# Transformer layer with gated delta-rule attention, spatial gating and gated feed-forward

A Trainium2 kernel in raw Bass, and a series of changes to it. Each change is traced through the code, then its result is given.

Weights stream through a ring of four half-blocks: SP loads `raw`, ACT copies it to `whi`, DVE subtracts to get `wlo`, and PE multiplies both against split activations into `acc`, ordered by `raw_in`, `hi_done`, `lo_done` and `half_used`. Heads are processed in four groups, and while one group's projections run, the start of its own delta-rule work and the rest of the previous group's are threaded between the weight steps through the `START` and `FINISH` tables of PE, ACT and DVE. For each group Pool inverts 32-wide diagonal blocks, the result returns as `diagT` by DMA, and PE merges the blocks into full inverses with `merge32_a`, `merge32_b`, `merge64_a` and `merge64_b`. ACT and DVE move the partial results from PSUM into `p32`, `inv`, `invT` and `p64`, counted by `merge_out`, `merge_act` and `merge_dve`. Many SBUF buffers share one region at fixed offsets, so semaphore waits also order the reuse of bytes.

## The inputs

The reference program's inputs, by name, type and shape:

~~~text
x: float32 [1, 256, 2048]
p: float32 [1, 1, 256, 256]
norm_mix: float32 [1, 2048]
w_in: float32 [1, 2048, 14368]
gm_v_norm: float32 [1, 1024]
gm_w_s: float32 [1, 8, 128, 128]
gm_b_s: float32 [1, 8, 128]
dn_conv_w: float32 [1, 4, 6144]
dn_a_log: float32 [1, 16]
dn_dt_bias: float32 [1, 16]
dn_out_norm: float32 [1, 128]
w_branch_a: float32 [1, 1024, 2048]
w_branch_b: float32 [1, 2048, 2048]
w_out: float32 [1, 2048, 2048]
norm_ffn: float32 [1, 2048]
w_gate_up: float32 [1, 2048, 11264]
w_down: float32 [1, 5632, 2048]
ple_norm: float32 [1, 2048]
w_ple_gate: float32 [1, 2048, 2048]
w_ple_proj: float32 [1, 256, 2048]
norm_final: float32 [2048]
~~~

## The kernel

This version passes the check below. Parts that the changes do not touch are left out, as marked.

~~~python
import numpy as np
import concourse.bass as bass
from concourse import mybir
F32 = mybir.dt.float32
F32R = mybir.dt.float32r
ACT = mybir.ActivationFunctionType
ALU = mybir.AluOpType
ds = bass.ds
P = 128
SEQ = 256
D = 2048
TILES = SEQ // P
KD = D // P
HEADS = 16
GROUP = 4
NGROUPS = HEADS // GROUP
GM = 1024
GMT = GM // P
FF = 5632
KF = FF // P
PLE = 256
COLS = 512
HALF_K = 2
RING = 4
LEAD = 3
EPS = 1e-6
BIG = 1e30
HID = D // P // HALF_K
HGM = GM // P // HALF_K
HFF = KF // HALF_K
NB = D // COLS
FB = FF // COLS
BLK_U, BLK_V, BLK_Q, BLK_K, BLK_DV, BLK_Z, BLK_GA, BLK_GB = 0, 2, 4, 8, 12, 16, 20, 24
C_MIX, C_FFN, C_PLE, C_FIN, C_GMV, C_DNO, C_CONV = 0, 16, 32, 48, 64, 72, 73
NCOL = C_CONV + 4 * 48
PLAN = [("qkv", 4, 3 * HID, (2, 1)), ("uv", 1, 4 * HID, (2, 2)), ("z", 2, 2 * HID, (1, 1)),
# ... lines 37 to 44 left out
TOTAL = _h
def half_of(phase, i, n):
    return H0[phase] + PER[phase] * i + n
def use_of(phase, i, buf, n):
    base, per = U0[phase]
    return base[buf] + per[buf] * i + n
def build(nc, win, wba, wa, wb, wo, wgu, wd, wpg, wpp, xT_d, pT_d, cols_d, hv_d, gmw_d, gmb_d, out_d):
    scratch_m = nc.dram_tensor("inv_in", (8, 4, 32, 32), F32, kind="Internal").ap()
    scratch_x = nc.dram_tensor("inv_out", (8, 4, 8, 4, 32), F32, kind="Internal").ap()
    cursor = [(nc.sbuf_base + 63) // 64 * 64]
    def at(name, shape, dt, offset=None):
        size = int(np.prod(shape[1:])) * 4
        if offset is None:
            offset = cursor[0]
            cursor[0] += (size + 31) // 32 * 32
        return nc.alloc_sbuf_tensor_at(name, shape, dt, offset=offset)
    def sem(name):
        return nc.alloc_semaphore(name)
    raw = at("raw", [P, RING, HALF_K, COLS], F32)
    whi = at("whi", [P, RING, HALF_K, COLS], F32R)
    wlo = at("wlo", [P, RING, HALF_K, COLS], F32R)
    xT = at("xT", [P, KD, SEQ], F32)
    ahi = at("ahi", [P, KD, SEQ], F32R)
    alo = at("alo", [P, KD, SEQ], F32R)
    region = cursor[0]
    cursor[0] += 2 * KF * SEQ * 4
    def shared(name, shape, dt, kib):
        return at(name, shape, dt, offset=region + int(kib * 1024))
    oT = shared("oT", [P, HEADS, SEQ], F32, 0)
    conv = [shared(f"conv_{c}", [P, GROUP, SEQ], F32, 16 + 4 * n) for n, c in enumerate("qkv")]
# ... lines 75 to 77 left out
    ktail = shared("ktail", [P, GROUP, P], F32, 42)
    qdec = shared("qdec", [P, GROUP, P], F32, 44)
    negm = shared("negm", [P, 8, P], F32, 46)
    qkT = shared("qkT", [P, 8, P], F32, 50)
    inv = shared("inv", [P, 8, P], F32, 54)
    invT = shared("invT", [P, 8, P], F32, 58)
    blk_m = shared("blk_m", [P, 32, 32], F32, 62)
    blk_x = shared("blk_x", [P, 32, 8], F32, 66)
    blk_eye = shared("blk_eye", [P, 32, 8], F32, 67)
    blk_t = shared("blk_t", [P, 32, 8], F32, 68)
    blk_xT = shared("blk_xT", [P, 8, 32], F32, 69)
    diagT = shared("diagT", [P, 8, 32], F32, 70)
    diag = shared("diag", [P, 8, 32], F32, 73)
    vnew = shared("vnew", [P, 8, P], F32, 74)
    p32 = shared("p32", [P, 8, 32], F32, 78)
    p64 = shared("p64", [64, 8, 64], F32, 79)
    nwT = shared("nwT", [P, GROUP, P], F32, 81)
    state = shared("state", [P, GROUP, P], F32, 83)
    vg = shared("vg", [P, TILES, GM], F32, 16)
    uT = shared("uT", [P, GMT, SEQ], F32, 28)
    gmw = shared("gmw", [P, GMT, P], F32, 62)
    gmb = shared("gmb", [P, GMT, P], F32, 66)
    ytmp = shared("ytmp", [P, GMT, SEQ], F32, 16)
    wba_sb = shared("wba_sb", [P, KD, 48], F32, 62)
    g1 = shared("g1", [48, SEQ], F32, 71)
    g2 = shared("g2", [48, SEQ], F32, 72)
    praw = shared("praw", [P, PLE // P, SEQ], F32, 70)
    mask_m = shared("mask_m", [P, P], F32, 85)
    mask_q = shared("mask_q", [P, P], F32, 85.5)
    bg = shared("bg", [80, SEQ], F32, 86)
    ident = shared("ident", [P, P], F32, 87)
    yahi = shared("yahi", [P, GMT, SEQ], F32R, 72)
    yalo = shared("yalo", [P, GMT, SEQ], F32R, 80)
# ... lines 111 to 115 left out
    flo = shared("flo", [P, KF, SEQ], F32R, 44)
    pw = shared("pw", [P, KD, SEQ], F32, 0)
    cols = at("cols", [P, NCOL], F32)
    ones = at("ones", [P, P], F32)
    R = at("R", [P, SEQ], F32)
    Rt = at("Rt", [P, SEQ], F32)
    hv = at("hv", [48, 3], F32)
    tok = at("tok", [P, 5, TILES, HEADS], F32)
    selg = at("selg", [48, GROUP], F32)
    length = at("length", [P, 3, 8], F32)
    rcol = at("rcol", [P, TILES], F32)
    vsum = at("vsum", [P, 2, TILES], F32)
    vrms = at("vrms", [P, TILES], F32)
    sqsum = at("sqsum", [P, 2, SEQ], F32)
    t = [at(f"t{n}", [P, GROUP, SEQ], F32) for n in range(3)]
    pre_at = cursor[0]
    pre = at("pre", [P, GROUP, SEQ + 4], F32)
    phi = at("phi", [P, PLE // P, SEQ], F32R, offset=pre_at)
    plo = at("plo", [P, PLE // P, SEQ], F32R, offset=pre_at + 2048)
    acc = [nc.alloc_psum_tensor(f"acc{n}", [P, 2, COLS], F32) for n in range(2)]
    ps = [nc.alloc_psum_tensor(f"ps{n}", [P, 2, COLS], F32) for n in range(2)]
    psf = [x[:].rearrange("p a n -> p (a n)") for x in ps]
    def heads(flat, width):
        return flat.rearrange("p (h n) -> p h n", n=width)
    accv = [heads(a[:].rearrange("p a n -> p (a n)"), SEQ) for a in acc]
    psv = [heads(x, SEQ) for x in psf]
    psq = [heads(x, P) for x in psf]
    raw_in = [sem(f"raw_in{n}") for n in range(RING)]
    hi_done, lo_done, half_used = sem("hi_done"), sem("lo_done"), sem("half_used")
# ... lines 145 to 151 left out
    ba_dve, ba_act, tok_T, tok_done = sem("ba_dve"), sem("ba_act"), sem("tok_T"), sem("tok_done")
    tok_eg = sem("tok_eg")
    pre_done, conv_mac, conv_done, conv_silu = sem("pre_done"), sem("conv_mac"), sem("conv_done"), sem("conv_silu")
    convv_silu = sem("convv_silu")
    qk_sq, sel_done, g_out = sem("qk_sq"), sem("sel_done"), sem("g_out")
    qk_len, qk_mean, k_inv, k_rooted, k_diag_done, k_rows_out = (sem("qk_len"), sem("qk_mean"), sem("k_inv"), sem("k_rooted"),
                                                                 sem("k_diag_done"), sem("k_rows_out"))
    k_normed, diff_done, decay_done, qdec_done = sem("k_normed"), sem("diff_done"), sem("decay_done"), sem("qdec_done")
    gram_m_out, gram_q_out, negm_done, qkT_done = sem("gram_m_out"), sem("gram_q_out"), sem("negm_done"), sem("qkT_done")
    kT_out, vT_out, k_scaled, v_scaled = sem("kT_out"), sem("vT_out"), sem("k_scaled"), sem("v_scaled")
    m_stored, m_in, x_inv, x_stored, invT_placed, inv_zero = (sem("m_stored"), sem("m_in"), sem("x_inv"), sem("x_stored"),
                                                           sem("invT_placed"), sem("inv_zero"))
    merge_out, merge_act, merge_dve = sem("merge_out"), sem("merge_act"), sem("merge_dve")
    delta_out, delta_act, delta_dve = sem("delta_out"), sem("delta_act"), sem("delta_dve")
    o_len, o_mean, o_root, o_diag, o_rows, ps_free = (sem("o_len"), sem("o_mean"), sem("o_root"), sem("o_diag"), sem("o_rows"),
                                                      sem("ps_free"))
    o_gained, diagT_in, eye_made, diag_turned = sem("o_gained"), sem("diagT_in"), sem("eye_made"), sem("diag_turned")
    gm_masked, v_gelu, v_mean, v_root, v_normed = sem("gm_masked"), sem("v_gelu"), sem("v_mean"), sem("v_root"), sem("v_normed")
    u_scaled, u_gelu, sv_out, sv_biased, ya_dve, ya_hi, ya_lo = (sem("u_scaled"), sem("u_gelu"), sem("sv_out"), sem("sv_biased"),
                                                               sem("ya_dve"), sem("ya_hi"), sem("ya_lo"))
    z_scaled, z_silu, z_gated, yb_hi, yb_lo = sem("z_scaled"), sem("z_silu"), sem("z_gated"), sem("yb_hi"), sem("yb_lo")
    gate_scaled, gate_sig, mix_prod, mix_hi, mix_lo = sem("gate_scaled"), sem("gate_sig"), sem("mix_prod"), sem("mix_hi"), sem("mix_lo")
    res = [{k: sem(f"{k}{n}") for k in ("x", "sq", "gain", "added", "hi", "lo")} for n in range(2)]
    ff_scaled, ff_silu, ff_gate, ff_prod, ff_hi, ff_lo = (sem("ff_scaled"), sem("ff_silu"), sem("ff_gate"), sem("ff_prod"),
                                                        sem("ff_hi"), sem("ff_lo"))
    p_in, p_hi, p_lo, pw_done = sem("p_in"), sem("p_hi"), sem("p_lo"), sem("pw_done")
    ple_scaled, ple_sig, ple_prod, ple_x, ple_sq, ple_gain = (sem("ple_scaled"), sem("ple_sig"), sem("ple_prod"), sem("ple_x"),
                                                            sem("ple_sq"), sem("ple_gain"))
    out_dve, out_pool, stored = sem("out_dve"), sem("out_pool"), sem("stored")
    def load_half(sp, src, row, h, n):
        if not (isinstance(h, int) and h < RING):
            sp.wait_ge(lo_done, h - RING + 1)
        sp.dma_start(raw[:, n % RING], src[ds(row, P), :].rearrange("p (k n) -> p k n", k=HALF_K)).then_inc(raw_in[n % RING], 16)
    def split_hi(act, phase, i, n):
# ... lines 186 to 189 left out
        if not (isinstance(h, int) and h < RING):
            act.wait_ge(half_used, h - RING + 1)
        nc.scalar.activation(whi[:, s], raw[:, s], ACT.Copy).then_inc(hi_done, 1)
    def split_lo(dve, phase, i, n):
        h, s = half_of(phase, i, n + LEAD), (n + LEAD) % RING
        if isinstance(h, int) and h >= TOTAL:
            return
        dve.wait_ge(hi_done, h + 1)
        nc.vector.tensor_tensor(wlo[:, s], raw[:, s], whi[:, s].bitcast(F32), ALU.subtract).then_inc(lo_done, 1)
    def use_half(pe, phase, i, n, buf, first, last, kt0, xhi, xlo, rows=False):
        s = n % RING
        pe.wait_ge(lo_done, half_of(phase, i, n) + 1)
        for kt in range(HALF_K):
            k = kt0 + kt
            begin, end = first and kt == 0, last and kt == HALF_K - 1
            if rows:
                for m in range(TILES):
                    xh, xl = xhi[:, k, m * P:(m + 1) * P], xlo[:, k, m * P:(m + 1) * P]
                    o = acc[buf][:, m]
                    nc.tensor.matmul(o, xh, whi[:, s, kt], start=begin, stop=False, skip_group_check=True)
                    nc.tensor.matmul(o, xh, wlo[:, s, kt], start=False, stop=False, skip_group_check=True)
                    mm = nc.tensor.matmul(o, xl, whi[:, s, kt], start=False, stop=end, skip_group_check=True)
            else:
                for m in range(4):
                    o = accv[buf][:, m]
                    wh, wl = whi[:, s, kt, m * P:(m + 1) * P], wlo[:, s, kt, m * P:(m + 1) * P]
                    nc.tensor.matmul(o, wh, xhi[:, k], start=begin and m % 2 == 0, stop=False, skip_group_check=True)
                    nc.tensor.matmul(o, wh, xlo[:, k], start=False, stop=False, skip_group_check=True)
                    mm = nc.tensor.matmul(o, wl, xhi[:, k], start=False, stop=end, skip_group_check=True)
        mm.then_inc(half_used, 1)
    def acc_free(pe, phase, i, buf, n):
        u = use_of(phase, i, buf, n)
        if not (isinstance(u, int) and u == 0):
            pe.wait_ge(acc_read[buf], u)
    def acc_full(eng, phase, i, end):
        eng.wait_ge(half_used, half_of(phase, i, end))
    def carry_wait(eng):
        eng.sem_inc(waits_carried, 1)
    def bc(ap, n):
        return ap.unsqueeze(2).to_broadcast([ap.shape[0], ap.shape[1], n])
    def over(r, n):
        return r.unsqueeze(1).to_broadcast([r.shape[0], n, r.shape[1]])
    def piece(ap, j):
        return ap[:, 2 * j:2 * j + 2]
    def tiles(ap, blk, j):
        return ap[:, ds(4 * blk + 2 * j, 2)]
    with nc.Block() as block:
# ... lines 237 to 244 left out
            def w_in_block(phase, i, blk, n0, skip=0):
                for n in range(skip, HID):
                    load_half(sp, win, (blk * HID + n) * P, half_of(phase, i, n0 + n), n0 + n)
# ... lines 248 to 291 left out
        def _(pool):
            g = nc.gpsimd
            def chain(ins, value):
                ins.then_inc(pool_step, 1)
                pool.wait_ge(pool_step, value)
            g.memset(ones[:], 1.0).then_inc(consts_made, 1)
            chain(g.memset(ident[:], 0.0), 1)
            g.affine_select(out=ident[:], in_=ident[:], compare_op=ALU.not_equal, fill=1.0, base=0,
                            pattern=[[-1, P]], channel_multiplier=1).then_inc(consts_made, 1)
            chain(g.memset(mask_m[:], 0.0), 2)
# ... lines 302 to 308 left out
            chain(g.memset(sqsum[:], 0.0), 4)
            g.memset(inv[:], 0.0)
            g.memset(invT[:], 0.0).then_inc(inv_zero, 1)
            g.memset(blk_eye[:], 0.0).then_inc(eye_made, 1)
            pool.wait_ge(eye_made, 1)
            for q in range(4):
                g.memset(blk_eye[32 * q:32 * q + 32].rearrange("p i c -> p (i c)")[:, 8 * q:256:33], 1.0).then_inc(eye_made, 1)
                pool.wait_ge(eye_made, q + 2)
            for q in range(8):
                pool.wait_ge(x0_sq, q + 1)
# ... lines 319 to 323 left out
            INV_STEPS = 63
            def invert(d, v):
# ... lines 326 to 334 left out
                g.tensor_copy(blk_xT[:], blk_x[:].rearrange("p i c -> p c i")).then_inc(x_inv, 1)
                pool.wait_ge(diagT_in, 16 * (d + 1))
                carry_wait(pool)
                for a in range(4):
                    g.tensor_copy(invT[32 * a:32 * a + 32, :, 32 * a:32 * a + 32], diagT[32 * a:32 * a + 32]).then_inc(invT_placed, 1)
                    pool.wait_ge(invT_placed, 4 * d + a + 1)
                    carry_wait(pool)
            v0 = 4
            with pool.Fori(0, NGROUPS) as d:
                invert(d, v0 + d * INV_STEPS)
            v0 += NGROUPS * INV_STEPS
            pool.wait_ge(x_stored, 64 * NGROUPS)
            pool.dma_start(gmw[:], gmw_d).then_inc(gm_in, 16)
            pool.dma_start(gmb[:].rearrange("p g n -> p (g n)"), gmb_d.to_broadcast([P, GM])).then_inc(gm_in, 16)
            pool.wait_ge(merge_out, 4 * NGROUPS - 3)
            pool.wait_ge(diag_turned, NGROUPS)
            pool.dma_start(praw[:], pT_d).then_inc(p_in, 16)
            pool.wait_ge(gm_in, 32)
            g.affine_select(out=gmw[:], in_=gmw[:], compare_op=ALU.is_ge, fill=0.0, base=0,
                            pattern=[[0, GMT], [1, P]], channel_multiplier=-1).then_inc(gm_masked, 1)
            def residual(n):
                s = res[n]
                pool.wait_ge(sq_summed, n + 1)
                g.memset(sqsum[:], 0.0).then_inc(s["added"], 1)
                pool.wait_ge(s["added"], 1)
                with pool.Fori(0, 2) as i:
                    for q in range(4):
                        pool.wait_ge(s["sq"], 4 * i + q + 1)
# ... lines 363 to 393 left out
        def _(pe):
            mm = nc.tensor.matmul
            def gemm(phase, i, n0, halves, buf, use, xhi, xlo, rows=False, after=None):
                acc_free(pe, phase, i, buf, use)
                for n in range(halves):
                    use_half(pe, phase, i, n0 + n, buf, n == 0, n == halves - 1, HALF_K * n, xhi, xlo, rows)
                    if after and n in after:
                        after[n]()
            def sum_squares(n):
                for k in range(2):
                    last = mm(psf[0][:, 0:SEQ], ones[:], sqsum[:, k], start=(k == 0), stop=(k == 1))
                last.then_inc(sq_summed, 1)
            def beta_a():
# ... lines 407 to 421 left out
            def first_sum():
                pe.wait_ge(sq_added, 8)
                sum_squares(0)
            pe.wait_ge(consts_made, 6)
            def x_part(c):
                return lambda: pe.wait_ge(x0_lo, c + 1)
            x_part(0)()
            def tok_tile(ap, h, m):
                return ap[:, h, m * P:(m + 1) * P]
            def columns(src, n, signal):
                for h in range(GROUP):
                    for m in range(TILES):
                        c = 8 * n + 2 * h + m
                        last = mm(psf[0][:, c:c + 1], tok_tile(src, h, m), ones[:, 0:1], start=True, stop=True)
                last.then_inc(signal, 1)
            def rows(src, signal):
                for b in range(2):
                    last = mm(ps[0][:, b], ones[:], piece(src, b).rearrange("p h n -> p (h n)"), start=True, stop=True)
                last.then_inc(signal, 1)
            def k_columns(g):
                pe.wait_ge(qk_sq, 2 * g + 1)
                columns(t[1], 1, qk_len)
            def k_rows(g):
                pe.wait_ge(k_diag_done, g + 1)
                rows(t[1], k_rows_out)
            def q_columns(g):
                pe.wait_ge(qk_sq, 2 * g + 2)
                pe.wait_ge(negm_done, g + 1)
                columns(t[0], 0, qk_len)
            def grams(g):
                pe.wait_ge(ps_free, g + 1)
                pe.wait_ge(sel_done, g + 1)
                for h in range(GROUP):
                    last = mm(psv[1][:, h], selg[32:48, h:h + 1].to_broadcast([16, P]), bg[32:48, :], start=True, stop=True)
                last.then_inc(g_out, 1)
                pe.wait_ge(k_normed, g + 1)
                for m in range(TILES):
                    for h in range(GROUP):
                        last = mm(psq[0][:, 4 * m + h], tok_tile(kn, h, m), tok_tile(kn, h, m), start=True, stop=True)
                last.then_inc(gram_m_out, 1)
            def transpose_k(g):
                pe.wait_ge(diff_done, 2 * g + 2)
                for m in range(TILES):
                    for h in range(GROUP):
                        last = nc.tensor.transpose(psq[1][:, 4 * m + h], tok_tile(kn, h, m), ident[:])
                last.then_inc(kT_out, 1)
            def gram_q(g):
                pe.wait_ge(conv_silu, 2 * g + 2)
                pe.wait_ge(k_scaled, 2 * g + 2)
                for m in range(TILES):
                    for h in range(GROUP):
                        last = mm(psq[1][:, 4 * m + h], tok_tile(kn, h, m), tok_tile(conv[0], h, m), start=True, stop=True)
                last.then_inc(gram_q_out, 1)
            def q_gram_columns(g):
                gram_q(g)
                q_columns(g)
            def transpose_v(d):
                pe.wait_ge(convv_silu, d + 1)
                pe.wait_ge(qkT_done, d + 1)
                for m in range(TILES):
                    for h in range(GROUP):
                        last = nc.tensor.transpose(psq[1][:, 4 * m + h], tok_tile(conv[2], h, m), ident[:])
                last.then_inc(vT_out, 1)
            PAIRS = ((0, 32), (64, 96))
            def merge32_a(d):
                pe.wait_ge(diagT_in, 16 * (d + 1))
                pe.wait_ge(qk_mean, 2 * d + 2)
                carry_wait(pe)
                for a, (top, low) in enumerate(PAIRS):
                    for x in range(8):
                        last = mm(ps[0][top:top + 32, a, 32 * x:32 * x + 32], negm[low:low + 32, x, top:top + 32],
                                  diagT[low:low + 32, x], start=True, stop=True)
                last.then_inc(merge_out, 1)
            def merge32_b(d):
                pe.wait_ge(merge_act, 5 * d + 2)
                pe.wait_ge(diag_turned, d + 1)
                pe.wait_ge(v_scaled, 2 * d + 2)
                carry_wait(pe)
                for a, (top, low) in enumerate(PAIRS):
                    for x in range(8):
                        last = mm(ps[1][top:top + 32, a, 32 * x:32 * x + 32], diag[top:top + 32, x],
                                  p32[top:top + 32, x], start=True, stop=True)
                for x in range(8):
                    last = mm(ps[1][32:64, 0, 256 + 32 * x:288 + 32 * x], p32[0:32, x], diag[0:32, x], start=True, stop=True)
                last.then_inc(merge_out, 1)
            def merge64_a(d):
                pe.wait_ge(invT_placed, 4 * d + 4)
                pe.wait_ge(merge_dve, 4 * d + 2)
                pe.wait_ge(merge_act, 5 * d + 5)
                carry_wait(pe)
                for x in range(8):
                    last = mm(ps[0][0:64, 0, 64 * x:64 * x + 64], negm[64:128, x, 0:64], invT[64:128, x, 64:128], start=True, stop=True)
                last.then_inc(merge_out, 1)
            def merge64_b(d):
                pe.wait_ge(merge_dve, 4 * d + 3)
                carry_wait(pe)
                for x in range(8):
                    last = mm(ps[0][0:64, 1, 64 * x:64 * x + 64], inv[0:64, x, 0:64], p64[:, x], start=True, stop=True)
                last.then_inc(merge_out, 1)
            def first_tile(d):
                pe.wait_ge(merge_dve, 4 * d + 4)
                for h in range(GROUP):
                    last = mm(psq[1][:, h], invT[:, h], vbeta[:, h], start=True, stop=True)
                last.then_inc(delta_out, 1)
                for h in range(GROUP):
                    last = mm(psq[1][:, 4 + h], kbeg[:, h], invT[:, 4 + h], start=True, stop=True)
                last.then_inc(delta_out, 1)
            def carry(d):
                pe.wait_ge(delta_act, 3 * d + 1)
                for h in range(GROUP):
                    last = mm(psq[0][:, h], ktail[:, h], vnew[:, h], start=True, stop=True)
                last.then_inc(delta_out, 1)
            def second_tile(d):
                pe.wait_ge(delta_dve, 2 * d + 2)
                for h in range(GROUP):
                    mm(psq[0][:, 4 + h], invT[:, 4 + h], vbeta[:, 4 + h], start=True, stop=False)
                    last = mm(psq[0][:, 4 + h], nwT[:, h], state[:, h], start=False, stop=True)
                last.then_inc(delta_out, 1)
            def outputs(d):
                pe.wait_ge(delta_act, 3 * d + 2)
                pe.wait_ge(qdec_done, d + 1)
                for h in range(GROUP):
                    mm(psv[1][:, h, 0:P], vnew[:, h], qkT[:, h], start=True, stop=True)
                    mm(psv[1][:, h, P:SEQ], vnew[:, 4 + h], qkT[:, 4 + h], start=True, stop=False)
                    last = mm(psv[1][:, h, P:SEQ], state[:, h], qdec[:, h], start=False, stop=True)
                last.then_inc(delta_out, 1)
            def o_columns(d, g=None):
                pe.wait_ge(delta_act, 3 * d + 3)
                if g is not None:
                    pe.wait_ge(k_normed, g + 1)
                columns(t[2], 2, o_len)
            def o_row(d):
                pe.wait_ge(o_diag, d + 1)
                rows(t[2], o_rows)
            FINISH = {3: transpose_v, 5: merge32_a, 6: merge32_b, 7: merge64_a, 8: merge64_b, 9: first_tile, 10: carry,
                      11: second_tile, 12: outputs}
            START = {15: grams, 18: transpose_k, 22: q_gram_columns}
            def stages(d, g, n0):
                steps = {}
                def put(n, f, *a):
                    if n0 <= n < n0 + HID:
                        steps.setdefault(n - n0, []).append(lambda: f(*a))
                if d is not None:
                    for n, f in FINISH.items():
                        put(n, f, d)
                    put(13, o_columns, d, g)
# ... lines 568 to 586 left out
            def spatial():
                pe.wait_ge(v_normed, TILES)
                pe.wait_ge(gm_masked, 1)
                pe.wait_ge(ps_free, NGROUPS + 1)
                for x in range(GMT):
                    for m in range(TILES):
# ... lines 593 to 609 left out
            def operand_ready(done, last):
                return lambda: pe.wait_ge(done, last)
# ... lines 612 to 617 left out
            def next_sum(n):
                def f():
                    pe.wait_ge(res[n]["added"], 9)
                    sum_squares(n + 1)
                return f
# ... lines 623 to 645 left out
            for j in range(2):
                pe.wait_ge(ple_sq, 7 + j)
                for k in range(2):
                    last = mm(psf[0][:, 0:SEQ], ones[:], t[1][:, 2 * j + k], start=False, stop=(j == 1 and k == 1))
            last.then_inc(sq_summed, 1)
        @block.scalar
        def _(act):
            f = nc.scalar.activation
            def split(phase, i, a, b):
                for n in range(a, b):
                    split_hi(act, phase, i, n)
            def root(n):
                act.wait_ge(mean_inv, 2 * n + 2)
                f(R[:], Rt[:], ACT.Sqrt).then_inc(r_done, 1)
            def x_hi(c):
                act.wait_ge(x0_gain, c + 1)
                f(ahi[:, 4 * c:4 * c + 4], t[2 * (c % 2)][:], ACT.Copy).then_inc(x0_hi, 1)
            def x_square(q):
                act.wait_ge(x_in[q // 2], 16)
                if q >= 2:
                    act.wait_ge(sq_added, q - 1)
                f(piece(t[1], q % 2), xT[:, 2 * q:2 * q + 2], ACT.Square).then_inc(x0_sq, 1)
# ... lines 668 to 674 left out
            def silu_qk(c, p, g):
                act.wait_ge(conv_done, 12 * g + 4 * (p + 1))
                f(conv[c][:], conv[c][:], ACT.Silu).then_inc(conv_silu, 1)
                act.wait_ge(conv_silu, 2 * g + p + 1)
                f(t[c][:], conv[c][:], ACT.Square).then_inc(qk_sq, 1)
            def silu_k(g):
                silu_qk(1, 0, g)
            def silu_q(g):
                silu_qk(0, 1, g)
            def k_root(d):
                act.wait_ge(k_inv, d + 1)
                f(length[:, 1], length[:, 1], ACT.Sqrt).then_inc(k_rooted, 1)
            def g_exp(d):
                act.wait_ge(g_out, d + 1)
                f(vnew[:, 4:8], psv[1][:, :, P:SEQ], ACT.Exp).then_inc(decay_done, 1)
            def decay_m(d):
                act.wait_ge(diff_done, 2 * d + 1)
                f(negm[:], negm[:], ACT.Exp, scale=-1.0).then_inc(decay_done, 1)
            def decay_q(d):
                act.wait_ge(diff_done, 2 * d + 2)
                f(qkT[:], qkT[:], ACT.Exp).then_inc(decay_done, 1)
            def silu_v(d):
                act.wait_ge(conv_done, 12 * d + 12)
                f(conv[2][:], conv[2][:], ACT.Silu).then_inc(convv_silu, 1)
            def copy_p32(d):
                act.wait_ge(merge_out, 4 * d + 1)
                for a, top in enumerate((0, 64)):
                    f(p32[top:top + 32], heads(ps[0][top:top + 32, a, 0:256], 32), ACT.Copy).then_inc(merge_act, 1)
                act.wait_ge(diag_turned, d + 1)
                for a in range(2):
                    part = slice(32 * a, 32 * a + 32)
                    f(inv[part, :, part], diag[part], ACT.Copy).then_inc(merge_act, 1)
            def copy_inv(d):
                act.wait_ge(merge_out, 4 * d + 2)
                f(inv[32:64, :, 0:32], heads(ps[1][32:64, 0, 256:512], 32), ACT.Copy).then_inc(merge_act, 1)
            def copy_v0(d):
                act.wait_ge(delta_out, 5 * d + 1)
                f(vnew[:, 0:4], psq[1][:, 0:4], ACT.Copy).then_inc(delta_act, 1)
            def copy_v1(d):
                act.wait_ge(delta_out, 5 * d + 4)
                f(vnew[:, 4:8], psq[0][:, 4:8], ACT.Copy).then_inc(delta_act, 1)
            def square_o(d):
                act.wait_ge(delta_out, 5 * d + 5)
                f(t[2][:], psv[1], ACT.Square).then_inc(delta_act, 1)
            def o_rt(d):
                act.wait_ge(o_mean, 2 * d + 2)
                f(length[:, 2], length[:, 2], ACT.Sqrt).then_inc(o_root, 1)
            def store_m(g):
                act.wait_ge(negm_done, g + 1)
                carry_wait(act)
                for a in range(4):
                    act.dma_start(scratch_m[:, a].rearrange("x i j -> i x j"),
                                  negm[32 * a:32 * a + 32, :, 32 * a:32 * a + 32]).then_inc(m_stored, 16)
            def load_m(g):
                act.wait_ge(m_stored, 64 * (g + 1))
                carry_wait(act)
                for q in range(4):
                    act.dma_start(blk_m[32 * q:32 * q + 32].rearrange("p i j -> p (i j)"),
                                  scratch_m.rearrange("x a i j -> (x a) (i j)")).then_inc(m_in, 16)
# ... lines 734 to 739 left out
            def load_diag(d):
                act.wait_ge(x_stored, 64 * (d + 1))
                carry_wait(act)
                act.dma_start(diagT[:], scratch_x.rearrange("x a c q i -> (a c q) x i")).then_inc(diagT_in, 16)
            FINISH = {2: (silu_v,), 3: (store_x,), 4: (load_diag,), 6: (copy_p32,), 7: (copy_inv,), 10: (copy_v0,), 12: (copy_v1,),
                      13: (square_o,), 14: (o_rt,)}
            START = {10: (silu_k,), 12: (k_root,), 16: (g_exp, decay_m, decay_q), 17: (store_m,), 18: (load_m,), 21: (silu_q,)}
# ... lines 747 to 754 left out
            def tails():
                act.wait_ge(ba_dve, 7)
                f(bg[64:80, 0:P], bg[32:48, 0:P], ACT.Exp, bias=bg[32:48, P - 1:P], scale=-1.0).then_inc(ba_act, 1)
            def tok_exp():
                act.wait_ge(tok_done, 2)
                f(tok[:, 3], tok[:, 1], ACT.Exp).then_inc(tok_eg, 1)
# ... lines 761 to 782 left out
            def v_block(b):
                acc_full(act, "uv", 0, HID * (b + 1))
                if b == 0:
                    act.wait_ge(qdec_done, NGROUPS)
                    act.wait_ge(gram_q_out, NGROUPS)
                for m in range(TILES):
                    x = f(vg[:, m, COLS * b:COLS * (b + 1)], acc[b][:, m], ACT.Gelu, scale=rcol[:, m:m + 1])
# ... lines 790 to 798 left out
            def u_block(b):
                act.wait_ge(ps_free, NGROUPS + 1)
                for j in range(2):
                    act.wait_ge(u_scaled, 2 * b + j + 1)
                    f(uT[:, 4 * b + 2 * j:4 * b + 2 * j + 2], piece(t[0], j), ACT.Gelu).then_inc(u_gelu, 1)
# ... lines 804 to 814 left out
            for j in range(2):
                act.wait_ge(ya_dve, j + 1)
                f(yahi[:, 4 * j:4 * j + 4], ytmp[:, 4 * j:4 * j + 4], ACT.Copy).then_inc(ya_hi, 1)
            act.wait_ge(p_in, 16)
            f(phi[:], praw[:], ACT.Copy).then_inc(p_hi, 1)
            with act.Fori(0, 2) as i:
                for b in range(2):
# ... lines 822 to 825 left out
                    for j in range(2):
                        act.wait_ge(z_gated, 4 * i + 2 * b + j + 1)
                        f(tiles(ybhi, 2 * i + b, j), piece(t[1], j), ACT.Copy).then_inc(yb_hi, 1)
            with act.Fori(0, NB) as i:
                for b in range(2):
# ... lines 831 to 835 left out
                for j in range(2):
                    act.wait_ge(mix_prod, 6 * i + 5 + j)
                    f(tiles(mhi, i, j), piece(t[2], j), ACT.Copy).then_inc(mix_hi, 1)
            def residual(n, phase, halves):
                s = res[n]
                with act.Fori(0, 2) as i:
                    for b in range(2):
# ... lines 843 to 848 left out
                        for j in range(2):
                            act.wait_ge(s["gain"], 4 * i + 2 * b + j + 1)
                            f(tiles(ahi, 2 * i + b, j), piece(t[0], j), ACT.Copy).then_inc(s["hi"], 1)
            residual(0, "out", HID)
            def ffn(i, first=False):
# ... lines 854 to 861 left out
                for j in range(2):
                    act.wait_ge(ff_prod, 2 * i + j + 1)
                    f(tiles(fhi, i, j), piece(t[2], j), ACT.Copy).then_inc(ff_hi, 1)
            ffn(0, first=True)
            with act.Fori(1, FB) as i:
# ... lines 867 to 888 left out
        def _(dve):
            v = nc.vector
            def split(phase, i, a, b):
                for n in range(a, b):
                    split_lo(dve, phase, i, n)
            def mean(n):
                dve.wait_ge(sq_summed, n + 1)
                v.tensor_scalar(Rt[:], psf[0][:, 0:SEQ], 1.0 / D, EPS, ALU.mult, ALU.add).then_inc(mean_inv, 1)
                dve.wait_ge(mean_inv, 2 * n + 1)
                v.reciprocal(Rt[:], Rt[:]).then_inc(mean_inv, 1)
# ... lines 899 to 904 left out
            def x_lo(c):
                dve.wait_ge(x0_hi, c + 1)
                v.tensor_tensor(alo[:, 4 * c:4 * c + 4], t[2 * (c % 2)][:], ahi[:, 4 * c:4 * c + 4].bitcast(F32),
                                ALU.subtract).then_inc(x0_lo, 1)
# ... lines 909 to 924 left out
            def convolve(c, p, g, pair):
                for tap in range(4):
                    for n in range(2):
# ... lines 928 to 936 left out
                        ins.then_inc(conv_done if tap == 3 else conv_mac, 1)
            def conv_a(c, p):
                return lambda g: convolve(c, p, g, 0)
            def conv_b(c, p):
                return lambda g: convolve(c, p, g, 1)
            def k_mean(g):
# ... lines 943 to 947 left out
            def q_mean(g):
                dve.wait_ge(qk_len, 2 * g + 2)
                v.tensor_scalar(length[:, 0], psf[0][:, 0:8], EPS, P * EPS, ALU.add, ALU.mult).then_inc(qk_mean, 1)
            def diagonal(c, signal):
                v.tensor_tensor(t[c][:].rearrange("p h (m n) -> p (h m) n", n=P), over(ident[:], 8), bc(length[:, c], P),
                                ALU.mult).then_inc(signal, 1)
            def k_diag(g):
                dve.wait_ge(k_rooted, g + 1)
                diagonal(1, k_diag_done)
            def norm_k(g):
                dve.wait_ge(k_rows_out, g + 1)
                v.tensor_tensor(kn[:], psv[0], conv[1][:], ALU.mult).then_inc(k_normed, 1)
            def decay_q(g):
                dve.wait_ge(conv_silu, 2 * g + 2)
                v.tensor_tensor(qdec[:], conv[0][:, :, P:SEQ], vnew[:, 4:8, :], ALU.mult).then_inc(qdec_done, 1)
            def token(k, m, h, d):
                return tok[:, k, m, ds(GROUP * d + h, 1)]
            def tokens(k, m, d):
                return bc(tok[:, k, m, ds(GROUP * d, GROUP)], P)
# ... lines 967 to 979 left out
            def make_negm(d):
# ... lines 981 to 986 left out
                x.then_inc(negm_done, 1)
            def scale_v(d):
                dve.wait_ge(vT_out, d + 1)
                for m in range(TILES):
                    v.tensor_tensor(vbeta[:, 4 * m:4 * m + 4], psq[1][:, 4 * m:4 * m + 4], tokens(0, m, d), ALU.mult).then_inc(v_scaled, 1)
            def scale_k(d):
                dve.wait_ge(kT_out, d + 1)
                v.tensor_tensor(ktail[:], psq[1][:, 0:4], tokens(2, 0, d), ALU.mult).then_inc(k_scaled, 1)
                v.tensor_tensor(kbeg[:], psq[1][:, 4:8], tokens(3, 1, d), ALU.mult).then_inc(k_scaled, 1)
            def make_qkT(d):
                dve.wait_ge(gram_q_out, d + 1)
                dve.wait_ge(decay_done, 3 * d + 3)
                v.tensor_tensor(qkT[:], psq[1], qkT[:], ALU.mult).then_inc(qkT_done, 1)
            def turn_diag(d):
                dve.wait_ge(diagT_in, 16 * (d + 1))
                v.transpose(diag[:].rearrange("p x i -> p (x i)"), diagT[:].rearrange("p x i -> p (x i)")).then_inc(diag_turned, 1)
            def copy_invT32(d):
                dve.wait_ge(merge_out, 4 * d + 2)
                for a, (top, low) in enumerate(((0, 32), (64, 96))):
                    v.tensor_copy(invT[top:top + 32, :, low:low + 32], heads(ps[1][top:top + 32, a, 0:256], 32)).then_inc(merge_dve, 1)
            def copy_p64(d):
                dve.wait_ge(merge_out, 4 * d + 3)
                v.tensor_copy(p64[:], heads(ps[0][0:64, 0], 64)).then_inc(merge_dve, 1)
            def copy_invT64(d):
                dve.wait_ge(merge_out, 4 * d + 4)
                v.tensor_copy(invT[0:64, :, 64:128], heads(ps[0][0:64, 1], 64)).then_inc(merge_dve, 1)
            def copy_nwT(d):
                dve.wait_ge(delta_out, 5 * d + 2)
                v.tensor_scalar(nwT[:], psq[1][:, 4:8], -1.0, None, ALU.mult).then_inc(delta_dve, 1)
            def copy_state(d):
                dve.wait_ge(delta_out, 5 * d + 3)
                v.tensor_copy(state[:], psq[0][:, 0:4]).then_inc(delta_dve, 1)
            def o_inv(d):
# ... lines 1020 to 1023 left out
                dve.wait_ge(delta_act, 3 * d + 3)
                v.tensor_scalar(oT[:, ds(GROUP * d, GROUP)], psv[1], cols[:, C_DNO:C_DNO + 1], None, ALU.mult).then_inc(o_gained, 1)
            def o_diagonal(d):
                dve.wait_ge(o_root, d + 1)
                diagonal(2, o_diag)
            def norm_o(d):
                dve.wait_ge(o_gained, d + 1)
                dve.wait_ge(o_rows, d + 1)
                o = oT[:, ds(GROUP * d, GROUP)]
                v.tensor_tensor(o, o, psv[0], ALU.mult).then_inc(ps_free, 1)
            def select_heads(g):
                v.tensor_copy(selg[32:48, :], ident[32:48, ds(32 + GROUP * g, GROUP)]).then_inc(sel_done, 1)
            FINISH = {0: (make_qkT, conv_a(2, 2)), 1: (conv_b(2, 2),), 4: (scale_v,), 5: (turn_diag,), 7: (copy_invT32,), 8: (copy_p64,),
                      9: (copy_invT64,), 10: (copy_nwT,), 11: (copy_state,), 14: (o_inv, o_diagonal), 15: (norm_o,)}
            START = {11: (select_heads,), 12: (k_mean, k_diag), 13: (norm_k,), 16: (diff_m, diff_q, make_negm),
                     18: (conv_a(0, 1),), 19: (conv_b(0, 1),), 20: (scale_k,), 21: (decay_q,), 23: (q_mean,)}
            CONV_K = {8: conv_a(1, 0), 9: conv_b(1, 0)}
            def steps(n, d, g):
                if g is not None:
                    for stage in START.get(n, ()):
                        stage(g)
                if d is not None:
                    for stage in FINISH.get(n, ()):
                        stage(d)
                if g is not None and n in CONV_K:
# ... lines 1049 to 1078 left out
            for n in range(3 * HID):
# ... lines 1080 to 1089 left out
                if n in (7, 15, 23):
                    evac(n // 8, 0)
            with dve.Fori(1, NGROUPS) as g:
                for n in range(3 * HID):
                    split_lo(dve, "qkv", g, n)
# ... lines 1095 to 1104 left out
            def v_scale():
                dve.wait_ge(v_root, 1)
                for m in range(TILES):
                    v.tensor_scalar(vg[:, m], vg[:, m], vrms[:, m:m + 1], None, ALU.mult).then_inc(v_normed, 1)
# ... lines 1109 to 1151 left out
            def take_lo(hi, lo, src, blk, done, signal, value):
                for j in range(2):
                    dve.wait_ge(done, value + j + 1)
                    v.tensor_tensor(tiles(lo, blk, j), piece(src, j), tiles(hi, blk, j).bitcast(F32), ALU.subtract).then_inc(signal, 1)
# ... lines 1156 to 1243 left out
def halves(w):
    k, n = w.shape
    x = w.reshape(k // (HALF_K * P), HALF_K, P, n // COLS, COLS).transpose(3, 0, 2, 1, 4)
    return np.ascontiguousarray(x.reshape(-1, HALF_K * COLS))
def features(a, n):
    return np.ascontiguousarray(a.reshape(SEQ, n, P).transpose(2, 1, 0))
def kernel(**inputs):
# ... lines 1251 to 1258 left out
    def per_feature(x):
        return x.reshape(-1, P).T
# ... lines 1261 to 1277 left out
    args = [nc.dram_tensor(f"in_{k}", x.shape, mybir.dt.from_np(x.dtype), kind="ExternalInput").ap() for k, x in arrays.items()]
    out = nc.dram_tensor("out_T", (P, KD, SEQ), F32, kind="ExternalOutput").ap()
# ... lines 1280 to 1284 left out
~~~

## The check

Each version is built for the chip and then run in the instruction-level simulator with its race detector on. The run must end, and the outputs must be finite and agree with the reference within bounds. A version can fail by a data race (a PSUM bank conflict among them), a semaphore race, a deadlock, NaN or inf, wrong values, a read of memory that it has not written, or a refusal by the build. The simulator fills memory that was never written with NaN and refuses most reads of bytes that still belong to an earlier tile.

## Change 1, to the kernel above

~~~diff
--- before.py
+++ after.py
@@ -87,7 +87,6 @@
     blk_t = shared("blk_t", [P, 32, 8], F32, 68)
     blk_xT = shared("blk_xT", [P, 8, 32], F32, 69)
     diagT = shared("diagT", [P, 8, 32], F32, 70)
-    diag = shared("diag", [P, 8, 32], F32, 73)
     vnew = shared("vnew", [P, 8, P], F32, 74)
     p32 = shared("p32", [P, 8, 32], F32, 78)
     p64 = shared("p64", [64, 8, 64], F32, 79)
@@ -165,7 +164,7 @@
     delta_out, delta_act, delta_dve = sem("delta_out"), sem("delta_act"), sem("delta_dve")
     o_len, o_mean, o_root, o_diag, o_rows, ps_free = (sem("o_len"), sem("o_mean"), sem("o_root"), sem("o_diag"), sem("o_rows"),
                                                       sem("ps_free"))
-    o_gained, diagT_in, eye_made, diag_turned = sem("o_gained"), sem("diagT_in"), sem("eye_made"), sem("diag_turned")
+    o_gained, diagT_in, eye_made = sem("o_gained"), sem("diagT_in"), sem("eye_made")
     gm_masked, v_gelu, v_mean, v_root, v_normed = sem("gm_masked"), sem("v_gelu"), sem("v_mean"), sem("v_root"), sem("v_normed")
     u_scaled, u_gelu, sv_out, sv_biased, ya_dve, ya_hi, ya_lo = (sem("u_scaled"), sem("u_gelu"), sem("sv_out"), sem("sv_biased"),
                                                                sem("ya_dve"), sem("ya_hi"), sem("ya_lo"))
@@ -347,7 +346,6 @@
             pool.dma_start(gmw[:], gmw_d).then_inc(gm_in, 16)
             pool.dma_start(gmb[:].rearrange("p g n -> p (g n)"), gmb_d.to_broadcast([P, GM])).then_inc(gm_in, 16)
             pool.wait_ge(merge_out, 4 * NGROUPS - 3)
-            pool.wait_ge(diag_turned, NGROUPS)
             pool.dma_start(praw[:], pT_d).then_inc(p_in, 16)
             pool.wait_ge(gm_in, 32)
             g.affine_select(out=gmw[:], in_=gmw[:], compare_op=ALU.is_ge, fill=0.0, base=0,
@@ -491,18 +489,21 @@
                     for x in range(8):
                         last = mm(ps[0][top:top + 32, a, 32 * x:32 * x + 32], negm[low:low + 32, x, top:top + 32],
                                   diagT[low:low + 32, x], start=True, stop=True)
+                for a, bank in ((0, 1), (1, 1), (2, 0)):
+                    part = slice(32 * a, 32 * a + 32)
+                    for x in range(8):
+                        last = mm(ps[0][part, bank, 256 + 32 * x:288 + 32 * x], diagT[part, x], ident[part, part], start=True, stop=True)
                 last.then_inc(merge_out, 1)
             def merge32_b(d):
-                pe.wait_ge(merge_act, 5 * d + 2)
-                pe.wait_ge(diag_turned, d + 1)
+                pe.wait_ge(merge_act, 6 * d + 5)
                 pe.wait_ge(v_scaled, 2 * d + 2)
                 carry_wait(pe)
                 for a, (top, low) in enumerate(PAIRS):
                     for x in range(8):
-                        last = mm(ps[1][top:top + 32, a, 32 * x:32 * x + 32], diag[top:top + 32, x],
+                        last = mm(ps[1][top:top + 32, a, 32 * x:32 * x + 32], inv[top:top + 32, x, top:top + 32],
                                   p32[top:top + 32, x], start=True, stop=True)
                 for x in range(8):
-                    last = mm(ps[1][32:64, 0, 256 + 32 * x:288 + 32 * x], p32[0:32, x], diag[0:32, x], start=True, stop=True)
+                    last = mm(ps[1][32:64, 0, 256 + 32 * x:288 + 32 * x], p32[0:32, x], inv[0:32, x, 0:32], start=True, stop=True)
                 last.then_inc(merge_out, 1)
             def merge64_a(d):
                 pe.wait_ge(invT_placed, 4 * d + 4)
@@ -700,10 +701,9 @@
                 act.wait_ge(merge_out, 4 * d + 1)
                 for a, top in enumerate((0, 64)):
                     f(p32[top:top + 32], heads(ps[0][top:top + 32, a, 0:256], 32), ACT.Copy).then_inc(merge_act, 1)
-                act.wait_ge(diag_turned, d + 1)
-                for a in range(2):
+                for a, bank in ((0, 1), (1, 1), (2, 0)):
                     part = slice(32 * a, 32 * a + 32)
-                    f(inv[part, :, part], diag[part], ACT.Copy).then_inc(merge_act, 1)
+                    f(inv[part, :, part], heads(ps[0][part, bank, 256:512], 32), ACT.Copy).then_inc(merge_act, 1)
             def copy_inv(d):
                 act.wait_ge(merge_out, 4 * d + 2)
                 f(inv[32:64, :, 0:32], heads(ps[1][32:64, 0, 256:512], 32), ACT.Copy).then_inc(merge_act, 1)
@@ -997,9 +997,6 @@
                 dve.wait_ge(gram_q_out, d + 1)
                 dve.wait_ge(decay_done, 3 * d + 3)
                 v.tensor_tensor(qkT[:], psq[1], qkT[:], ALU.mult).then_inc(qkT_done, 1)
-            def turn_diag(d):
-                dve.wait_ge(diagT_in, 16 * (d + 1))
-                v.transpose(diag[:].rearrange("p x i -> p (x i)"), diagT[:].rearrange("p x i -> p (x i)")).then_inc(diag_turned, 1)
             def copy_invT32(d):
                 dve.wait_ge(merge_out, 4 * d + 2)
                 for a, (top, low) in enumerate(((0, 32), (64, 96))):
@@ -1033,7 +1030,7 @@
                 v.tensor_tensor(o, o, psv[0], ALU.mult).then_inc(ps_free, 1)
             def select_heads(g):
                 v.tensor_copy(selg[32:48, :], ident[32:48, ds(32 + GROUP * g, GROUP)]).then_inc(sel_done, 1)
-            FINISH = {0: (make_qkT, conv_a(2, 2)), 1: (conv_b(2, 2),), 4: (scale_v,), 5: (turn_diag,), 7: (copy_invT32,), 8: (copy_p64,),
+            FINISH = {0: (make_qkT, conv_a(2, 2)), 1: (conv_b(2, 2),), 4: (scale_v,), 7: (copy_invT32,), 8: (copy_p64,),
                       9: (copy_invT64,), 10: (copy_nwT,), 11: (copy_state,), 14: (o_inv, o_diagonal), 15: (norm_o,)}
             START = {11: (select_heads,), 12: (k_mean, k_diag), 13: (norm_k,), 16: (diff_m, diff_q, make_negm),
                      18: (conv_a(0, 1),), 19: (conv_b(0, 1),), 20: (scale_k,), 21: (decay_q,), 23: (q_mean,)}
~~~

The DVE transpose of `diagT` into `diag` and the semaphore `diag_turned` give way to identity matmuls in `merge32_a`, whose PSUM results `copy_p32` copies into `inv` for `merge32_b`. Two things are to be checked: whether the wait of `merge64_a` on `merge_act` still puts `copy_inv` before `merge64_b` reads `inv`, and whether the new `ps[0]` columns hold no live data when `merge32_a` writes them.

`copy_p32` now increments `merge_act` five times and `copy_inv` once, six per group. `merge64_a` still waits for `5 * d + 5`, no more than the `6 * d + 5` that `merge32_b` has already awaited, so that wait does not cover `copy_inv`. The weight ring does. `copy_inv` is step 7 of ACT's `FINISH`; the step 8 split behind it raises `hi_done` for half 11, for which DVE's step 8 `split_lo` waits before `copy_p64`. The Trainium skill's "PSUM — Partial Sum Buffer" gives both engines strict FIFO queues. `copy_p64` supplies the `4 * d + 3` of `merge_dve` that `merge64_b` awaits, so `inv[32:64, :, 0:32]` is written.

In `ps[0]`, `q_columns` waits for `negm_done` before reusing the Gram columns, and `merge32_a` waits for `qk_mean`, raised by `q_mean` after reading columns 0 to 7. The products occupy partitions 0–31 of bank 0 and 64–95 of bank 1; the transposes occupy 0–63 of bank 1 and 64–95 of bank 0, disjoint. `merge32_b` holds PE until all five copies have read them, ahead of the overwriting `merge64_a` and `merge64_b`.

Verdict: it passes the check.

Result: the version passed the check.

## Change 2, to the kernel above

~~~diff
--- before.py
+++ after.py
@@ -347,7 +347,6 @@
             pool.dma_start(gmw[:], gmw_d).then_inc(gm_in, 16)
             pool.dma_start(gmb[:].rearrange("p g n -> p (g n)"), gmb_d.to_broadcast([P, GM])).then_inc(gm_in, 16)
             pool.wait_ge(merge_out, 4 * NGROUPS - 3)
-            pool.wait_ge(diag_turned, NGROUPS)
             pool.dma_start(praw[:], pT_d).then_inc(p_in, 16)
             pool.wait_ge(gm_in, 32)
             g.affine_select(out=gmw[:], in_=gmw[:], compare_op=ALU.is_ge, fill=0.0, base=0,
~~~

The Pool engine no longer waits on `diag_turned` before it starts the DMA that loads `praw`. Two things are to be checked: whether the last `turn_diag` has finished reading `diagT`, whose bytes `praw` overlays, before that DMA writes, and whether the `merge_out` wait and Pool's own order cover the reads of `diagT` by `merge32_a` and `invert`.

`diagT` occupies 70 to 71 KiB of the shared region (8 × 32 × 4 bytes per partition), and `praw` occupies 70 to 72 KiB, so the DMA overwrites all of `diagT`. `turn_diag` reads `diagT` on DVE at step 5 and announces its end only through `diag_turned`. The wait left directly before the DMA is `merge_out` at `4 * NGROUPS - 3`, which is 13, reached by `merge32_a` of group 3. `merge32_a` waits for `diagT_in` and `qk_mean`. The first is the transpose's own input condition; the second comes from `q_mean`, before `turn_diag` in DVE's order. PE's `use_half` at step 5 needs half 5, which DVE split at step 2. None of these puts the last `turn_diag` before the DMA.

The other readers are covered. The thirteenth `merge_out` rides on the last matmul of `merge32_a`, and matmuls complete in program order per the Trainium skill's "TensorE: Matmul & The Clock Gate". `invert` waits for `invT_placed` after each of its four copies. The write of `praw` and the DVE read of `diagT` therefore remain unordered, a data race.

Verdict: it fails with a data race.

Result: the version failed with a data race.

~~~text
RaceCondition: Single-core race (core 0)
WRITE(praw_88) without proper synchronization with prior op READ(diagT_73) which is DVE instruction #513, but this WRITE is only synchronized with DVE instructions through #507. The current op is SDMA packets on SWDGE queue 0 (qPoolDynamic) engines 0,1,2,3,4,5,6,7,8,9,10,11,12,13,14,15 (#2 on engine 0).
Prior Instruction I-13959 : DVE StreamTranspose wait:S[diagT_in]>=64 out=[dt.float32@diag_74_set:[[256, 128], [1, 256]]] in=[dt.float32@diagT_73_set:[[256, 128], [1, 256]]]  update:S[diag_turned]++1
Current Instruction I-2615 :  PL DMACopy wait:S[merge_out]>=13 out=[dt.float32@praw_88_set:[[512, 128], [1, 512]]] in=[dt.float32@in_pT_set:[[512, 128], [1, 512]]] queue=qPoolDynamic mode=Copy oob_is_err=True cce_op=AluOpType.bypass single_packet=False ant_dge_precooked=False  update:S[p_in]+=16
~~~

## Change 3, on top of change 1

~~~diff
--- before.py
+++ after.py
@@ -508,7 +508,7 @@
             def merge64_a(d):
                 pe.wait_ge(invT_placed, 4 * d + 4)
                 pe.wait_ge(merge_dve, 4 * d + 2)
-                pe.wait_ge(merge_act, 5 * d + 5)
+                pe.wait_ge(merge_act, 6 * d + 6)
                 carry_wait(pe)
                 for x in range(8):
                     last = mm(ps[0][0:64, 0, 64 * x:64 * x + 64], negm[64:128, x, 0:64], invT[64:128, x, 64:128], start=True, stop=True)
~~~

The wait of `merge64_a` on `merge_act` changes from `5 * d + 5` to `6 * d + 6`. Two things are to be checked: whether `copy_p32` and `copy_inv` give `merge_act` exactly six increments per group without waiting on `merge64_a`, and whether `merge64_b`, which itself waits only on `merge_dve`, reads `inv` after `copy_inv` has written it.

In the version it starts from, `copy_p32` increments `merge_act` twice for `p32` and three times for the diagonal blocks of `inv`, and `copy_inv` adds one: six per group, 24 over four groups. `copy_p32` waits for `merge_out` at `4 * d + 1`, from `merge32_a`. `copy_inv` waits for `4 * d + 2`, from `merge32_b`, which itself asks `merge_act` only for `6 * d + 5`, the five of `copy_p32`. PE runs `merge32_b` at step 6 and `merge64_a` at step 7. All six increments are thus obtainable before `merge64_a`, and `6 * d + 6` is exactly the one from `copy_inv`.

`merge64_b` reads `inv[0:64, x, 0:64]`, which includes the block `inv[32:64, :, 0:32]` that `copy_inv` writes. Its wait is `merge_dve` at `4 * d + 3`. Of DVE's four increments per group, `copy_invT32` gives two and `copy_p64` the third, and `copy_p64` waits for `merge_out` at `4 * d + 3`, raised by `merge64_a`. Since `merge64_a` starts only after the sixth `merge_act`, the chain from `copy_inv` through `merge64_a` and `copy_p64` to `merge64_b` is closed.

Verdict: it passes the check.

Result: the version passed the check.
